# A change to a kernel

A Trainium2 kernel in raw Bass. Each change is traced through the code before it is run; then its result is given, and at the end why.

## The inputs

From the reference program:

~~~python
D_MODEL = 1024
BATCH = 1
SEQ = 512
DEPTH = 1
DEC_BATCH = 8
DEC_SEQ = 16
PAST_LEN = 512
CHUNK = 64
D_CONV = 1024
CONV_W = 3
N_RET_HEADS = 4
RET_DK = 256
RET_DV = 512
D_RET_QK = N_RET_HEADS * RET_DK
D_RET_V = N_RET_HEADS * RET_DV
D_FF = 2816
ROPE_BASE = 10000.0
LN_EPS = 1e-5
GN_EPS = 1e-6
ALPHA = (2 * DEPTH) ** 0.25
BETA = (8 * DEPTH) ** -0.25
SPLITS = (D_CONV, D_CONV, D_CONV, D_RET_QK, D_RET_QK, D_RET_V, D_RET_V, D_MODEL, D_MODEL)
D_IN = sum(SPLITS)
kernel_name = "hybrid_shortconv_retention_macaron_deepnorm_step"
_drawn_inputs = setup_inputs
def setup_inputs(seed: int = 0) -> dict:
    key = jax.random.key(seed)
    ks = jax.random.split(key, 24)
    f32 = jnp.float32
    def nrm(k, shape, scale):
        return jax.random.normal(k, shape, f32) * scale
    def gain(k):
        return 1.0 + nrm(k, (DEPTH, D_MODEL), 0.02)
    def bias(k):
        return nrm(k, (DEPTH, D_MODEL), 0.02)
    col_scale = jnp.concatenate([
        jnp.full((n,), BETA if i in (2, 5) else 1.0, f32) for i, n in enumerate(SPLITS)])
    return {
        "x_prompt": nrm(ks[0], (BATCH, SEQ, D_MODEL), 1.0),
        "x_sample": nrm(ks[1], (DEC_BATCH, DEC_SEQ, D_MODEL), 1.0),
        "cache_conv": nrm(ks[2], (DEPTH, DEC_BATCH, CONV_W - 1, D_CONV), 1.0),
        "state_ret": nrm(ks[3], (DEPTH, DEC_BATCH, N_RET_HEADS, RET_DK, RET_DV), 1.0),
        "ln1_g": gain(ks[4]),
        "ln1_b": bias(ks[5]),
        "ffn1_w_up": nrm(ks[6], (DEPTH, D_MODEL, 2 * D_FF), D_MODEL ** -0.5),
        "ffn1_w_down": nrm(ks[7], (DEPTH, D_FF, D_MODEL), BETA * D_FF ** -0.5),
        "w_in": nrm(ks[8], (DEPTH, D_MODEL, D_IN), D_MODEL ** -0.5) * col_scale,
        "conv_w": nrm(ks[9], (DEPTH, CONV_W, D_CONV), CONV_W ** -0.5),
        "w_conv_br": nrm(ks[10], (DEPTH, D_CONV, D_MODEL), BETA * D_CONV ** -0.5),
        "w_ret_br": nrm(ks[11], (DEPTH, D_RET_V, D_MODEL), BETA * D_RET_V ** -0.5),
        "w_out": nrm(ks[12], (DEPTH, D_MODEL, D_MODEL), BETA * D_MODEL ** -0.5),
        "ln2_g": gain(ks[13]),
        "ln2_b": bias(ks[14]),
        "ffn2_w_up": nrm(ks[15], (DEPTH, D_MODEL, 2 * D_FF), D_MODEL ** -0.5),
        "ffn2_w_down": nrm(ks[16], (DEPTH, D_FF, D_MODEL), BETA * D_FF ** -0.5),
        "ln3_g": gain(ks[17]),
        "ln3_b": bias(ks[18]),
    }
def setup_inputs(seed=0):
    import zlib
    import numpy as np
    out = dict(_drawn_inputs(seed))
    spreads = {}
    factors = {'ln2_g': 2.717, 'ln2_b': 2.836, 'ln3_g': 2.875, 'ln3_b': 2.903}
    for name, (base, spread) in spreads.items():
        noise = np.random.default_rng([zlib.crc32(name.encode()), seed]).standard_normal(out[name].shape)
        drawn = base * np.exp(spread * noise) if base else spread * noise
        out[name] = __import__('jax').numpy.asarray(drawn.astype(out[name].dtype))
    for name, factor in factors.items():
        out[name] = (out[name] * factor).astype(out[name].dtype)
    return out
~~~

## The kernel

This version passes the check below. Parts that the changes do not touch are left out, as marked.

~~~python
from contextlib import ExitStack
import concourse.bass as bass
import numpy as np
from concourse import mybir
D = 1024
NP, NS_, TS = 512, 8, 16
NT = NP + NS_ * TS
TT = NT // 128
PT = NP // 128
HALF = NT // 2
KT = D // 128
D_FF = 2816
# ... lines 13 to 15 left out
H, DK, DV = 4, 256, 512
# ... lines 17 to 26 left out
LEAD = 1
X_PIECES = [(half, range(k, k + 2)) for half in range(2) for k in range(0, KT, 2)]
NSPL = 3
FIRST_PARTS = [(0, (u,)) for u in range(4)] + [(j, us) for j in range(1, KT // 2) for us in ((0, 1, 2), (3,))]
FIRST_LOADS = [(0, 0, 2), (0, 2, 4)] + [(j, 0, 4) for j in range(1, KT // 2)]
# ... lines 32 to 38 left out
HEAD_BANKS = 62
# ... lines 40 to 77 left out
PROJECTIONS = [(what, j) for j, more in enumerate((("s0", "s1", "gc1"), ("s2", "s3", "gr1"), ("s4", "gc2", "gr2"),
# ... lines 79 to 84 left out
PROJ_BANKS = 2 * 4 + 3 * QUADS + 2 * TT * len(GROUPS) + 2 * TT + 2 * 4
HEADS_BANKS = PROJ_BANKS + 3 * len(PROJECTIONS) + 1 + 2 * 2 + 2 * KT
# ... lines 87 to 111 left out
    def __init__(self, at=0):
        self.at = at
# ... lines 114 to 117 left out
    def add(self, k=1):
        self.at += k
# ... lines 120 to 181 left out
def build_layer(nc, a):
# ... lines 183 to 185 left out
    with ctx:
# ... lines 187 to 206 left out
        ones = sb("ones", [128, HALF], f32r)
# ... lines 208 to 229 left out
        pu = Region(slab).take("pu", [128, 2, 3, HALF])
# ... lines 231 to 233 left out
        th, tl = fm.take("th", [128, 4, 4 * HALF], f32r), fm.take("tl", [128, 4, 4 * HALF], f32r)
        t32 = nc.alloc_sbuf_tensor_at("t32", [128, 4, 4 * HALF], f32, offset=fm.at - 4 * 16 * HALF)
# ... lines 236 to 241 left out
        x_first = Region(h_at).take("x_first", [128, 2, KT, HALF])
        ct = [nc.alloc_sbuf_tensor_at(f"ct{n}", [128, 4, NT], f32, offset=at + 4 * HALF)
              for n, at in enumerate((xh_at, xl_at))]
        def quad_tile(n):
            return ct[n][:, :, 0:HALF]
        pm = Region(h_at)
        ccbuf, cy = pm.take("ccbuf", [128, 4, HALF]), pm.take("cy", [128, 4, HALF])
        ctp = [pm.take(f"ctp{n}", [128, 4, HALF]) for n in range(2)]
# ... lines 250 to 259 left out
        ogh, ogl = om.take("ogh", [128, 4, NT], f32r), om.take("ogl", [128, 4, NT], f32r)
# ... lines 261 to 270 left out
        SC0 = [0, 512, 896, 1152, 1280]
# ... lines 272 to 275 left out
        on = Region(hm.at).take("on", [128, PT, DV])
# ... lines 277 to 279 left out
        sch, scl = hm.take("sch", [128, 1408], f32r), hm.take("scl", [128, 1408], f32r)
# ... lines 281 to 284 left out
        v4 = [sv.take(n, [128, DV], f32r) for n in ("v4h", "v4l")]
# ... lines 286 to 291 left out
        xt = Region(sums_at + 4 * 16 * HALF)
        xt.level_with(xh_at)
        t_at = [xt.at + 16 * HALF * n for n in range(4)]
# ... lines 295 to 309 left out
        def first_part(plain, beside, n):
            j, us = FIRST_PARTS[n]
            c = slice(256 * j, 256 * j + 256)
# ... lines 313 to 318 left out
        def load_of_part(n):
            j, us = FIRST_PARTS[n]
            return next(m for m, (i, u0, u1) in enumerate(FIRST_LOADS) if i == j and u0 <= us[0] < u1)
        ps = ctx.enter_context(nc.psum_tensor("ps", [128, 8, 512], f32))
# ... lines 323 to 336 left out
        psum_full, psum_free = sem("psum_full"), sem("psum_free")
# ... lines 338 to 357 left out
        head_ready = sem("head_ready")
        packed = sem("packed")
        keys_masked = sem("keys_masked")
        swish_sig_made, swish_made, swish_in, k4_made = (
            sem(n) for n in ("swish_sig_made", "swish_made", "swish_in", "k4_made"))
# ... lines 363 to 391 left out
        def pair(b):
            return ps[:, b:b + 2, 0:HALF]
# ... lines 394 to 397 left out
        def gated_parts(n):
            if n < 4:
                dp, pt = n // 2, n % 2
                dvs = slice(2 * dp, 2 * dp + 2)
# ... lines 402 to 404 left out
                return part(ogh), part(ogl), tmp, part(sg)
            return ogh[:, :, NP:NT], ogl[:, :, NP:NT], four(ogt[:, 0:512]), sg[:, :, NP:NT]
        U_V, U_K, U_SC, U_O0, U_OP, U_G = 0, 5, 10, 14, 15, 19
# ... lines 408 to 410 left out
        assert U_S0 + 8 == HEAD_BANKS
        def slot_free(engine, c):
# ... lines 413 to 416 left out
            elif c in FIRST_IN_DEAD:
                engine.wait_ge(psum_full, HEADS_BANKS + H * HEAD_BANKS)
            elif used_before(c):
                engine.wait_ge(chunk_used, used_before(c))
        def load_first(engine, n):
            j, u0, u1 = FIRST_LOADS[n]
            engine.dma_start(opening[:, j, u0:u1, :], a["opening"][j, :, u0:u1, :]).then_inc(first_loaded[n], 16)
        @block.sync
        def _(sync):
# ... lines 426 to 443 left out
            def load_x(n):
                half, ks = X_PIECES[n]
                f = slice(ks[0], ks[-1] + 1)
# ... lines 447 to 472 left out
                if not is_spilled(q):
                    return
                what, j = PROJECTIONS[q]
                if is_gate(q):
                    sync.wait_ge(gate_made, gates_made(q))
                    at = 2 * int(what[2])
                    dst = a["gate_c" if what[1] == "c" else "gate_r"][:, at:at + 2, :]
                elif is_swish(q):
                    sync.wait_ge(swish_made, swishes(q + 1))
                    (h0, m0), (h1, m1) = swish_tiles(int(what[1]))
                    dst = (a["swish"][h0, :, m0:m1 + 1, :] if h0 == h1 else
                           a["swish"][h0:h1 + 1, :, m0, :].rearrange("h p c -> p h c"))
                else:
                    sync.wait_ge(psum_free, PROJ_BANKS + 3 * (q + 1))
                    dst = a["qk"][j, "qk".index(what)]
                sync.dma_start(dst, tiles_of(ctp[q % 2])).then_inc(spilled[q % 2], 16)
            def projections():
                load(4)
                fourth = SECOND + FIRST_UNITS - 1
                sync.wait_ge(raw_loaded[slot_of(fourth)], 16 * loads_of_slot(fourth))
                sync.wait_ge(hi_loaded[slot_of(fourth)], 16 * high_loads_of_slot(fourth))
                for t0, t1 in ((0, EARLY), (EARLY, TT)):
                    sync.wait_ge(z_ready, t1)
                    sync.dma_start(a["z_scratch"][:, t0:t1, :], z[:, t0:t1, :]).then_inc(z_saved, 16)
                load(2)
                load_quad(1)
                load(1)
                sync.wait_ge(gate_made, 4)
                sync.dma_start(a["gate_c"][:, 0:2, :], yr[:, 0:2, :]).then_inc(gates_saved, 16)
                sync.dma_start(a["gate_r"][:, 0:2, :], yr[:, 2:4, :]).then_inc(gates_saved, 16)
                for q in range(1, len(PROJECTIONS)):
                    load_quad(1)
                    spill(q - 1)
                load(2)
                sync.wait_ge(conv_ready, KT)
                sync.wait_ge(gates_saved, 32)
                for p in range(2):
                    sync.wait_ge(spilled[p], 16 * spills(len(PROJECTIONS), p))
                for m in range(0, KT, 2):
                    sync.dma_start(yr[:, m:m + 2, :], a["gate_c"][:, m:m + 2, :]).then_inc(gate_c_in[m // 2], 16)
                sync.wait_ge(gate_made, GATES)
                sync.dma_start(a["gate_r"][:, 6:8, :], tiles_of(ccbuf)).then_inc(last_gates_saved, 16)
                load(KT - 3)
            def head_loads(i):
                load(HEAD_CHUNKS - 2)
                sync.wait_ge(psum_full, HEADS_BANKS + i * HEAD_BANKS + U_O0 + 1)
                for slot in range(4):
                    sync.dma_start(state[:, slot, :].rearrange("p (k e) -> p k e", k=2),
                                   dram_state("state_ret", 1, slot, i)).then_inc(state_in[slot], 16)
                sync.wait_ge(psum_full, HEADS_BANKS + i * HEAD_BANKS + U_OP + 1)
                sync.wait_ge(packed, i * 24 + 12)
                sync.dma_start(sg[:, 0:SWISH_TILES, :], a["swish"][i]).then_inc(swish_in, 16)
            ffn(0)
            projections()
            for i in range(H - 1):
                head_loads(i)
                load(2)
            head_loads(H - 1)
            sync.wait_ge(last_gates_saved, 16)
            sync.wait_ge(mix_saved, 16 * 4)
            sync.wait_ge(psum_full, HEADS_BANKS + (H - 1) * HEAD_BANKS + U_T)
            for n in range(KT // 2):
                ms = slice(2 * n, 2 * n + 2)
                sync.dma_start(gate_r[:, ms, :], a["gate_r"][:, ms, :]).then_inc(gate_r_in[n], 16)
                sync.dma_start(mix[:, ms, :], a["mix"][:, ms, :]).then_inc(mix_in[n], 16)
                if n in (0, 2):
                    load(1)
            load(KT)
            sync.wait_ge(merged_ready, KT)
            for slot in range(4):
                sync.wait_ge(state_out[slot], 32 * H)
            load_quad(2)
            load_quad(2)
            ffn(1)
            for t in range(ADDED, TT - 1):
                sync.wait_ge(y_done, t - ADDED + 1)
                sync.dma_start(y_rows(t), y[:, t, :]).then_inc(y_out, 16)
            sync.wait_ge(y_done, TT - ADDED + 1)
            sync.dma_start(cols(1, 512, y_rows(TT - 1)), cols(1, 512, y[:, TT - 1, :])).then_inc(y_out, 16)
            assert (ck.at, qk.at) == (CHUNKS, sum(QUAD_COUNT))
        @block.gpsimd
        def _(pool):
            ck, hk, qk = Count(FIRST_HI), Count(FIRST_HI), Count()
            def high(n):
                while hk.at < min(n, CHUNKS):
                    c = hk.at
                    r = slot_of(c)
                    if c not in BY_ACT:
                        slot_free(pool, c)
                        pool.dma_start(w_hi(r), a["weights"][c]).then_inc(hi_loaded[r], 16)
                    hk.add()
            def low():
                c = ck.at
                high(c + 1)
                r = slot_of(c)
                pool.wait_ge(raw_loaded[r], 16 * loads_of_slot(c))
                if c in BY_ACT:
                    pool.wait_ge(hi_made, BY_ACT.index(c) + 1)
                else:
# ... lines 572 to 656 left out
        def _(pe):
# ... lines 658 to 665 left out
            def mm3(out, lhs, rhs, start, stop, adds=False):
                mm(out, lhs[1], rhs[0], start, False, adds)
                mm(out, lhs[0], rhs[1], False, False, adds)
                return mm(out, lhs[0], rhs[0], False, stop, adds)
            def bank(n=1):
                b = bk.at % 8
                if bk.past(8):
                    pe.wait_ge(psum_free, bk(n - 8))
                bk.add(n)
                return b
# ... lines 676 to 681 left out
            def idle_products(n, b):
                for _ in range(n):
                    mm(ps[:, b, 0:HALF], ones[:, 0:128], ones[:, :], True, True)
            def unit(w_of, x_hi, x_lo, kts, x_wait=None):
                b = bank(2)
                for half in range(2):
                    c = slice(half * HALF, (half + 1) * HALF)
                    for k in range(kts):
                        if x_wait:
                            x_wait(half, k)
                        last = mm3(ps[:, (b + half) % 8, 0:HALF], w_of(k), (x_hi[:, k, c], x_lo[:, k, c]),
                                   k == 0, k == kts - 1)
                    last.then_inc(psum_full, 1)
            def by_halves(own, w_ofs, x, kts, before_half, chunk_each=False, before_unit=None,
                          before_k=None):
                for half in range(2):
                    before_half(half)
                    c = slice(half * HALF, (half + 1) * HALF)
                    for u, w_of in enumerate(w_ofs):
                        if before_unit:
                            before_unit(half, u)
                        for k in range(kts):
                            if before_k:
                                before_k(half, u, k)
                            last = mm3(ps[:, (own + 2 * u) % 8 + half, 0:HALF], w_of(k),
                                       (x[0][:, k, c], x[1][:, k, c]), k == 0, k == kts - 1)
                        if half == 1:
                            last.then_inc(psum_full, 2)
                            owed[0] = chunk_each
# ... lines 711 to 714 left out
            def natural(n_chunks, l_hi, l_lo, before=None, led=None):
                b0 = bk.at - LEAD if led is not None else bk.at
                def product(s, k, t):
                    if k == 0:
                        bank()
                    tok, kk = slice(t * 128, (t + 1) * 128), k % 2
                    last = mm3(ps[:, (b0 + t) % 8, :], (l_hi[:, k, tok], l_lo[:, k, tok]),
                               (cols(kk, 512, w_hi(s)), cols(kk, 512, w_lo(s))),
                               k == 0, k == 2 * n_chunks - 1)
                    if k == 2 * n_chunks - 1:
                        last.then_inc(psum_full, 1)
# ... lines 726 to 734 left out
            def out_products():
                b0 = bk.at
                done = {}
                def product(s, half, k, t):
                    at = last_bank(t, half)
                    n = done[t, half] = done.get((t, half), 0) + 1
                    if n == 1:
                        pe.wait_ge(psum_free, b0 + at - 7)
                    tok, kk = slice(t * 128, (t + 1) * 128), k % 2
                    last = mm3(ps[:, (b0 + at) % 8, :], (xh[:, k, tok], xl[:, k, tok]),
                               (cols(kk, 512, w_hi(s)), cols(kk, 512, w_lo(s))), n == 1, n == KT)
                    if n == KT:
                        last.then_inc(psum_full, 1)
# ... lines 748 to 769 left out
            def last_products(b0, bank_of, freed):
                done = {(t, 0): 2 for t in range(LEAD)}
                def product(s, half, k, t):
                    n = done[t, half] = done.get((t, half), 0) + 1
                    if n == 1:
                        pe.wait_ge(psum_free, b0 + freed(t, half))
                    tok, kk = slice(t * 128, (t + 1) * 128), k % 2
                    last = mm3(ps[:, (b0 + bank_of(t, half)) % 8, :], (hh[:, k, tok], hl[:, k, tok]),
                               (cols(kk, 512, w_hi(s)), cols(kk, 512, w_lo(s))), n == 1, n == 4)
                    if n == 4:
                        last.then_inc(psum_full, 1)
# ... lines 781 to 823 left out
            def first_down():
                slots, b0 = [], bk.at
                def product(n, t, k):
                    tok = slice(t * 128, (t + 1) * 128)
                    last = mm3(ps[:, (b0 + n * TT + t) % 8, :], (hh[:, k, tok], hl[:, k, tok]),
                               (cols(k, 512, w_hi(slots[n])), cols(k, 512, w_lo(slots[n]))), k == 0, k == 1)
                    if k == 1:
                        last.then_inc(psum_full, 1)
                wide = [(0, t) for t in range(TT)] + [(1, t) for t in range(8 - TT)]
                for k in range(2):
                    pe.wait_ge(h_ready, hr(k + 1))
                    for n, t in wide:
                        if k == 0:
                            if t == 0:
                                slots.append(chunk())
                            bank()
# ... lines 840 to 842 left out
                for t in range(8 - TT, TT):
                    bank()
# ... lines 845 to 847 left out
            def lead_down():
                pe.wait_ge(h_ready, hr(2))
                s = chunk()
                for t in range(LEAD):
                    b, tok = bank(), slice(t * 128, (t + 1) * 128)
                    for kk in range(2):
                        mm3(ps[:, b, :], (hh[:, kk, tok], hl[:, kk, tok]),
                            (cols(kk, 512, w_hi(s)), cols(kk, 512, w_lo(s))), kk == 0, False)
                return s
            def product(bank_at, slot, x, start):
                for k in range(4):
                    last = mm3(ps[:, bank_at, 0:HALF], (cols(k, 128, wqh[:, slot, :]), cols(k, 128, wql[:, slot, :])),
                               (x[0][:, k, :], x[1][:, k, :]), start and k == 0, k == 3, adds=not start)
                return last
            first_half, second_half = slice(0, HALF), slice(HALF, NT)
# ... lines 863 to 867 left out
            def first_product(n):
                pe.wait_ge(quad_ready, operand(n, A11))
                roles[n] = bank_roles(bank(3))
                bk.add(banks_of(n) - 3)
                product(roles[n][0], SLOT[A11], b11, True).then_inc(chain_full, 1)
            def quad(n):
# ... lines 874 to 905 left out
                product(w, SLOT[S4], b22, False).then_inc(psum_full, banks_of(n))
                return led
            def opening_units():
                own = bk.at
                bk.add(2 * FIRST_UNITS)
                def products(u, half, k, passes):
                    w, x, c = (w_hi(slot_of(u)), w_lo(slot_of(u))), (xh, xl), slice(half * HALF, (half + 1) * HALF)
                    for w_part, x_part in passes:
                        last = mm(ps[:, (own + 2 * u + half) % 8, 0:HALF], cols(k, 128, w[w_part]),
                                  x[x_part][:, k, c], k == 0 and (w_part, x_part) == passes[0] and start[0],
                                  k == KT - 1 and (w_part, x_part) == (0, 0))
                    return last
# ... lines 918 to 921 left out
                for k in range(2):
                    products(0, 0, k, ((0, 0),))
                start[0] = False
                pe.wait_ge(first_low, 1)
                for k in range(2):
                    products(0, 0, k, ((1, 0),))
                start[0] = True
                pe.wait_ge(first_hi, 1)
                for k in range(2):
                    products(1, 0, k, ((0, 0),))
                start[0] = False
                pe.wait_ge(x_ready, 1)
                for k in range(2):
                    products(0, 0, k, ((0, 1),))
                pe.wait_ge(first_low, 2)
                for k in range(2):
                    products(1, 0, k, ((1, 0), (0, 1)))
                start[0] = True
                for n, (j, us) in enumerate(FIRST_PARTS):
# ... lines 941 to 944 left out
                    for u in us:
                        for k in range(2 * j, 2 * j + 2):
                            products(u, 0, k, all_three)
                for u in range(FIRST_UNITS):
                    ck.add()
                    for k in range(KT):
                        if u == 0 and k % 2 == 0:
                            pe.wait_ge(x_ready, KT // 2 + k // 2 + 1)
                        last = products(u, 1, k, all_three)
                    last.then_inc(psum_full, 2)
# ... lines 955 to 979 left out
            def to_T(pieces):
                for t, q in pieces:
                    b = bank()
# ... lines 983 to 988 left out
                    for k in range(4):
                        last = nc.tensor.transpose(cols(k, 128, ps[:, transposed_bank(b, t, q), :]),
                                                   cols(4 * q + k, 128, z[:, t, :]), ident[:, :])
                        if owed[0]:
                            owed[0] = False
                            last.then_inc(chunk_used, 1)
                    last.then_inc(psum_full, 1)
# ... lines 996 to 999 left out
            def first_units():
                own, kept = bk.at, (zr.at - EARLY) * 2
                used = []
                def products(u, half, k, which, start, stop):
                    s, c = used[u], slice(half * HALF, (half + 1) * HALF)
                    w_part, x_part = which
                    w_of, x_of = (w_hi(s), w_lo(s))[w_part], (xh, xl)[x_part]
                    return mm(ps[:, (own + 2 * u + half) % 8, 0:HALF], cols(k, 128, w_of), x_of[:, k, c], start, stop)
# ... lines 1008 to 1020 left out
                for q in range(2):
                    ks = range(4 * q, 4 * q + 4)
                    pe.wait_ge(x_high, kept + HIGHS_BEFORE[q])
                    for k in ks:
                        products(0, 0, k, (0, 0), k == 0, False)
# ... lines 1026 to 1028 left out
                    for k in ks:
                        products(0, 0, k, (0, 1), False, False)
                assert chunk() == s0
                for k in range(KT):
                    products(0, 0, k, (1, 0), False, k == KT - 1)
                for u in range(1, FIRST_UNITS - 1):
# ... lines 1035 to 1039 left out
                    for k in range(KT):
                        products(u, 0, k, (1, 0), k == 0, False)
                        products(u, 0, k, (0, 1), False, False)
                        products(u, 0, k, (0, 0), False, k == KT - 1)
# ... lines 1044 to 1046 left out
                pe.wait_ge(x_kept, kept + 3)
                for k in range(KT):
                    products(u, 0, k, (0, 0), k == 0, False)
                    products(u, 0, k, (0, 1), False, False)
                late_tiles()
                assert chunk() == s
                for k in range(KT):
                    products(u, 0, k, (1, 0), False, k == KT - 1)
                for u in range(FIRST_UNITS):
                    pe.wait_ge(x_kept, kept + 2 * EARLY + u + 1)
                    for k in range(KT):
                        if u == 0 and k % 4 == 0:
                            pe.wait_ge(x_low, kept + 2 * EARLY + (TT - EARLY) * (k // 4 + 1))
                        products(u, 1, k, (1, 0), k == 0, False)
                        products(u, 1, k, (0, 1), False, False)
                        last = products(u, 1, k, (0, 0), False, k == KT - 1)
                    last.then_inc(psum_full, 2)
                    owed[0] = True
            def transposed(srcs, done=True):
                b = bank()
                for k, src in enumerate(srcs):
                    last = nc.tensor.transpose(cols(k, 128, ps[:, b, :]), src, ident[:, :])
                    if owed[0]:
                        owed[0] = False
                        last.then_inc(chunk_used, 1)
                last.then_inc(psum_full, 1)
            def head_wait():
                hd.add()
                pe.wait_ge(head_ready, hd())
            def state_products(group, slots):
                for bb in slots:
                    kc.add()
                    pe.wait_ge(keys_masked, kc())
                    for d in range(2):
                        b = bank()
                        last = mm(ps[:, b, :], km[:, bb, d * 128:(d + 1) * 128],
                                  vp[:, bb, :], True, True)
                    last.then_inc(psum_full, 2)
            def cross(group, i):
                b = bank()
                for bb in range(4):
                    pe.wait_ge(state_in[bb], i * 48 + 16 * (group + 1))
                for d in range(2):
                    for bb in range(4):
                        rows = slice(32 * bb, 32 * bb + 32)
                        last = mm(ps[rows, b, :], qx[:, 2 * group + d, rows], cols(d, DV, state[:, bb, :]),
# ... lines 1093 to 1098 stand in the diff
                head_wait()
                for t in range(TT):
                    transposed([rot[:, k, t * 128:(t + 1) * 128] for k in range(2)])
                for j in range(TT):
                    if j != 4:
                        b = bank()
                    at, q0, n = (0, j * 128, NP - j * 128) if j < 3 else ((j - 3) * 256, (j - 1) * 128, 256)
                    kt = slice(j * 128, (j + 1) * 128)
                    for d in range(2):
                        last = mm3(ps[:, b, at:at + n], (kh[:, d, kt], kl[:, d, kt]),
                                   (qh[:, d, q0:q0 + n], ql[:, d, q0:q0 + n]), d == 0, d == 1)
                    if j != 3:
                        last.then_inc(psum_full, 1)
# ... lines 1112 to 1120 stand in the diff
                        last = mm3(ps[:, b, :], (sch[:, c:c + 128], scl[:, c:c + 128]),
                                   (vh[:, j, :], vl[:, j, :]), j == 0, j == t)
                    last.then_inc(psum_full, 1)
                assert bk.at - u0 == U_G
                unit_of_chunk()
                bk.add()
                assert bk.at - u0 == U_O1
                assert cross(1, i) == samples
                pe.wait_ge(psum_free, u0 + U_G)
                for dp in range(2):
                    for t in range(0, PT, 2):
                        transposed([cols(2 * dp + k, 128, on[:, t + n, :]) for n in range(2) for k in range(2)])
                assert bk.at - u0 == U_SP
                for d in range(2):
                    b = bank()
                    c = slice(d * 128, (d + 1) * 128)
                    for j in range(PT):
                        last = mm3(ps[:, b, :], (knh[:, j, c], knl[:, j, c]), (vh[:, j, :], vl[:, j, :]),
                                   j == 0, j == PT - 1)
                    last.then_inc(psum_full, 1)
                    if d == 0:
                        assert bk.at - u0 == U_T5
                        pe.wait_ge(psum_free, u0 + U_T + 1)
                        transposed([cols(k, 128, on5[:, :]) for k in range(4)])
                assert bk.at - u0 == U_S1A
                state_products(1, (0, 1))
                assert bk.at - u0 == U_OUT
                for m in range(4):
                    s = chunk()
# ... lines 1150 to 1157 stand in the diff
                    owed[0] = True
                    if m == 0:
                        state_products(1, (2, 3))
                state_products(0, range(4))
            def projections():
                first_units()
                assert bk.at == PROJ_BANKS
                for q in range(len(PROJECTIONS)):
                    quad(PROJ + q)
                unit_of_chunk()
                unit_of_chunk(zh, zl, lambda half, k: pe.wait_ge(conv_ready, k + 1))
                for _ in range(KT - 1):
                    unit_of_chunk(zh, zl)
            ffn(True)
            pe.wait_ge(consts_in, 32)
            begin_stage()
            projections()
            assert bk.at == HEADS_BANKS
            for i in range(H):
                head(i)
            out_products()
            begin_stage()
            ffn(False)
            assert ck.at == CHUNKS
        @block.scalar
        def _(act):
            bk, root, ad, sn, hi, kept = (Count() for _ in range(6))
            roles, merged = {}, {}
            def result(ins):
                ad.add()
                ins.then_inc(act_done, 1)
            def copy(out, in_, **kw):
                return nc.scalar.activation(out, in_, ACT.Copy, **kw)
            def full(n=1):
                b = bk.at % 8
                bk.add(n)
                act.wait_ge(psum_full, bk())
                return b
            def ln_load(k):
                act.dma_start(lng[:, :], a[f"ln{k}_g"].to_broadcast([128, D])).then_inc(ln_in, 16)
                act.dma_start(lnb[:, :], a[f"ln{k}_b"].to_broadcast([128, D])).then_inc(ln_in, 16)
            def quad_hi_part(n, what):
                act.wait_ge(quad_loaded[2 * (n % NQRAW) + (what != A11)], 16 * (n // NQRAW + 1))
                if what == S12:
                    act.wait_ge(later_sums, 2 * n + 1)
                if what == S3:
# ... lines 1204 to 1209 left out
            def chain_copy(n, product, out, **kw):
                act.wait_ge(chain_full, chained(n, product))
                copy(out, ps[:, roles[n][0], 0:HALF], **kw).then_inc(chain_copied, 1)
# ... lines 1213 to 1332 left out
            def high_part(t, q, b):
                part = slice(4 * q, 4 * q + 4), slice(t * 128, (t + 1) * 128)
                copy(xh[:, part[0], part[1]], four(ps[:, b, :])).then_inc(x_high, 1)
            def natural_part(t, q, b):
                part = slice(4 * q, 4 * q + 4), slice(t * 128, (t + 1) * 128)
# ... lines 1338 to 1340 left out
            def to_T(pieces):
# ... lines 1342 to 1344 left out
                for n, piece in enumerate(HIGH_ORDER if early else pieces):
                    act.wait_ge(psum_full, at + pieces.index(piece) + 1)
# ... lines 1347 to 1359 left out
            for n, (half, ks) in enumerate(X_PIECES):
                c, f = slice(half * HALF, (half + 1) * HALF), slice(ks[0], ks[-1] + 1)
# ... lines 1362 to 1436 left out
            def head(i):
                u0 = bk.at
# ... lines 1439 to 1446 left out
                for t in range(TT):
                    b = full()
                    result(copy(vh[:, t, :] if t < PT else v4[0][:, :], ps[:, b, :]))
# ... lines 1450 to 1455 left out
                act.wait_ge(psum_free, u0 + U_K)
                pack(vp, 0, v4[0])
                pack(vp, 1, v4[1])
                pack(vp, 2, v4[0])
# ... lines 1460 to 1464 left out
                bk.add(U_G - U_SC)
                def gate(half):
                    b = full()
                    result(nc.scalar.activation(cols(half, HALF, sg[:, SWISH_TILES, :]), ps[:, b, 0:HALF], ACT.Sigmoid))
# ... lines 1469 to 1486 left out
                state_store(i, 1, (0, 1), u0 + U_S1A)
                act.wait_ge(psum_free, u0 + U_S1A)
# ... lines 1489 to 1492 left out
                act.wait_ge(psum_full, u0 + U_S1B + 4)
                masked_keys(0)
                state_store(i, 1, (2, 3), u0 + U_S1B)
# ... lines 1496 to 1500 left out
                state_store(i, 0, range(4), u0 + U_S0)
                bk.add(u0 + HEAD_BANKS - bk.at)
# ... lines 1503 to 1516 left out
            act.wait_ge(psum_full, bk(EARLY))
# ... lines 1518 to 1563 left out
        def _(dve):
            bk, ad, st, hr, zr, root, lo, xc = (Count() for _ in range(8))
            V = nc.vector
            def step(ins):
                st.add()
                ins.then_inc(dve_step, 1)
            def after():
                dve.wait_ge(dve_step, st())
            def full(n=1):
                b = bk.at % 8
                bk.add(n)
                dve.wait_ge(psum_full, bk())
# ... lines 1576 to 1581 left out
            def split(hi, lo, x):
                step(V.tensor_copy(hi, x))
                after()
# ... lines 1585 to 1601 left out
            def x_sum(stage, n):
                def quarter(k, half):
                    return (xin[:, k:k + 4, half * HALF:(half + 1) * HALF] if stage else x_first[:, half, k:k + 4, :])
# ... lines 1605 to 1659 left out
            def conv_prompt(j, m):
                u, y, c = tile(ccbuf, m), tile(cy, m), 2 * j + m
                after()
                dve.wait_ge(conv_made, j)
                step(V.tensor_scalar(y[:, 0:NP], u[:, 0:NP], conv_weight(2, c), None, ALU.mult))
                for n in (1, 0):
                    late = 2 - n
                    after()
                    step(V.scalar_tensor_tensor(out=y[:, late:NP], in0=u[:, 0:NP - late], scalar=conv_weight(n, c),
                                                in1=y[:, late:NP], op0=ALU.mult, op1=ALU.add))
            def conv_sample(j):
# ... lines 1671 to 1673 left out
                after()
                for u, y, old, c in parts:
                    step(V.tensor_scalar(y, u, conv_weight(2, c), None, ALU.mult))
                for n in (1, 0):
                    late = 2 - n
                    after()
# ... lines 1680 to 1683 left out
                for n in (1, 0):
                    after()
# ... lines 1686 to 1692 left out
            def after_projection(q):
# ... lines 1694 to 1705 left out
                if what == "cb":
                    after()
# ... lines 1708 to 1710 left out
            def quad(n):
# ... lines 1712 to 1727 left out
                if projects:
                    after()
                    if q and spills(q, q % 2):
                        dve.wait_ge(spilled[q % 2], 16 * spills(q, q % 2))
                elif m % 2:
                    after()
                elif m:
                    dve.wait_ge(h_summed, m // 2)
                tt(c[:, 3, :], pu[:, n % 2, 2, :], ps[:, w, 0:HALF], ALU.subtract).then_inc(c22_made, 1)
# ... lines 1737 to 1745 left out
                tt(c[:, 0:2, :], pu[:, n % 2, 0:2, :], ps[:, y:y + 2, 0:HALF], ALU.add).then_inc(psum_free, banks_of(n))
# ... lines 1747 to 1759 left out
            def rotate(raw_tile):
                after()
# ... lines 1762 to 1765 left out
                after()
                step(tt(rot[:, 0, :], rope[:, 0, :], rot[:, 0, :], ALU.subtract))
                step(tt(rot[:, 1, :], rope[:, 1, :], rot[:, 1, :], ALU.add))
                after()
# ... lines 1770 to 1870 left out
            def inv_of_root(c0, c1):
# ... lines 1872 to 1874 left out
                after()
                step(tt(t, inv, inv, ALU.mult))
                after()
                step(tt(t, t, rt[:, 0, c0:c1], ALU.mult))
                after()
                step(V.tensor_scalar(t, t, -0.5, 1.5, ALU.mult, ALU.add))
                after()
                step(tt(inv, inv, t, ALU.mult))
                after()
# ... lines 1884 to 1886 left out
            def inv_deviation(tiles):
                after()
                for t in tiles:
                    step(V.bn_aggr(mv[:, t, :], stats[:, t, :]))
                after()
                inv_root(tiles[0], tiles[-1] + 1, LN_EPS / ALPHA ** 2)
            def scale_and_shift(tiles, parts=((slice(0, D), z_ready),)):
                for t in tiles:
                    for c, ready in parts:
                        step(V.scalar_tensor_tensor(out=z[:, t, c], in0=z[:, t, c], scalar=mv[:, t, 0:1],
                                                    in1=lng[:, c], op0=ALU.subtract, op1=ALU.mult))
                        after()
                        V.scalar_tensor_tensor(out=z[:, t, c], in0=z[:, t, c], scalar=rt[:, 2, t:t + 1],
                                               in1=lnb[:, c], op0=ALU.mult, op1=ALU.add).then_inc(ready, 1)
            def end_stage(k, scale, residual=z):
# ... lines 1902 to 1920 left out
                scale_and_shift(early[2:], ((slice(0, D // 2), half_ready), (slice(D // 2, D), z_ready)))
# ... lines 1922 to 1939 left out
            def last_norm(scale):
                b0 = bk.at
                def summed(half, t):
                    full()
                    zt = cols(half, 512, z[:, t, :])
                    V.scalar_tensor_tensor(out=zt, in0=ps[:, (b0 + final_bank(t, half)) % 8, :], scalar=scale, in1=zt,
# ... lines 1946 to 1955 left out
                def inv_deviation_of(tiles):
                    c = slice(tiles[0], tiles[-1] + 1)
# ... lines 1958 to 1962 left out
                    after()
                    if len(tiles) == 1:
                        step(V.scalar_tensor_tensor(out=t, in0=inv, scalar=inv, in1=v, op0=ALU.mult, op1=ALU.mult))
                    else:
                        step(tt(t, inv, inv, ALU.mult))
                        after()
                        step(tt(t, t, v, ALU.mult))
                    after()
                    step(V.scalar_tensor_tensor(out=inv, in0=t, scalar=3.0, in1=inv, op0=ALU.subtract, op1=ALU.mult))
                    after()
# ... lines 1973 to 1988 left out
                for t in range(ADDED, TT - 1):
                    scale_and_bias(t, (slice(0, D),))
# ... lines 1991 to 1994 left out
                scale_and_bias(TT - 1, (slice(0, 512), slice(512, D)))
# ... lines 1996 to 1999 left out
            def to_T(pieces):
                early = pieces is EARLY_PIECES
                at = bk.at
                for t, q in LOW_ORDER if early else pieces:
# ... lines 2004 to 2006 left out
                    dve.wait_ge(psum_full, at + n + 1)
                    dve.wait_ge(x_high, highs(xc(), (t, q)))
                    part = slice(4 * q, 4 * q + 4), slice(t * 128, (t + 1) * 128)
# ... lines 2010 to 2025 left out
            for n, (half, ks) in enumerate(X_PIECES):
                c, f = slice(half * HALF, (half + 1) * HALF), slice(ks[0], ks[-1] + 1)
# ... lines 2028 to 2032 left out
            ffn(0)
            end_stage(1, 0.5 / ALPHA)
            projections()
            step(V.memset(vp[96:128, :, :].bitcast(f32), 0.0))
            step(V.memset(kp[96:128, :, :].bitcast(f32), 0.0))
            def normalise(b, c, out, freed=1):
                V.tensor_scalar(out, ps[:, b, :], mv[:, c, 0:1], rt[:, 2, c:c + 1],
                                ALU.subtract, ALU.mult).then_inc(psum_free, freed)
            def signal_head():
                after()
                V.memset(rt[:, 3, 5:6], 0.0).then_inc(head_ready, 1)
            def gated(n):
                b = full()
                _, _, tmp, silu = gated_parts(n)
                if n < 4:
                    tt(tmp, ps[:, b, :].rearrange("p (t k r) -> p t k r", t=2, k=2), silu,
                       ALU.mult).then_inc(psum_free, 1)
                else:
                    tt(tmp, four(ps[:, b, :]), silu, ALU.mult).then_inc(psum_free, 1)
            def gated_lo(n):
                act_result()
                hi, lo, tmp, _ = gated_parts(n)
                step(tt(lo, tmp, hi.bitcast(f32), ALU.subtract))
            def head(i):
                u0 = bk.at
                if i:
                    query(i)
                rotate(k_raw)
                split(kh[:, :, :], kl[:, :, :], rot[:, :, :]).then_inc(head_ready, 1)
                for t in range(TT):
                    b = full()
                    act_result()
                    hi, lo = (vh[:, t, :], vl[:, t, :]) if t < PT else (v4[0][:, :], v4[1][:, :])
                    tt(lo, ps[:, b, :], hi.bitcast(f32), ALU.subtract).then_inc(psum_free, 1)
                bk.add(U_SC - U_K)
                def decayed(j, c0, n, at, more=0):
                    return tt(sc[:, SC0[j]:SC0[j] + n], ps[:, (u0 + U_SC + min(j, 3)) % 8, c0:c0 + n],
                              ht[:, at:at + n], ALU.mult)
                def scores_split(c0, c1):
                    step(V.tensor_copy(sch[:, c0:c1], sc[:, c0:c1]))
                    after()
                    return tt(scl[:, c0:c1], sc[:, c0:c1], sch[:, c0:c1].bitcast(f32), ALU.subtract)
                full()
                step(decayed(0, 0, NP, HT_S))
                full()
                step(decayed(1, 0, NP - 128, HT_S))
# ... lines 2079 to 2085 stand in the diff
                step(decayed(3, 128, 128, HT_S))
                bk.add()
                decayed(4, 384, 128, HT_M).then_inc(psum_free, 5)
                dve.wait_ge(psum_free, bk())
                after()
                scores_split(SC0[2], SC0[4] + 128).then_inc(head_ready, 1)
                for t in (PT, *range(PT)):
                    hi, lo = (knh[:, t, :], knl[:, t, :]) if t < PT else (k4[0][:, :], k4[1][:, :])
                    last = split(hi, lo, kd[:, t, :])
                    if t == PT:
                        last.then_inc(k4_made, 1)
                    else:
                        step(last)
                banks = []
                for c in range(PT):
                    banks.append(full())
                    step(V.bn_stats(stats[:, c, 0:6], ps[:, banks[c], :]))
                after()
                V.memset(rt[:, 3, 0:1], 0.0)
                for c in range(PT):
                    step(V.bn_aggr(mv[:, c, :], stats[:, c, 0:6]))
                after()
                inv_root(0, PT, GN_EPS)
                for c in range(PT):
                    normalise(banks[c], c, on[:, c, :])
                for half in range(2):
                    act_result()
                    s, b = cols(half, HALF, sg[:, SWISH_TILES, :]), full()
                    tt(s, ps[:, b, 0:HALF], s, ALU.mult).then_inc(psum_free, 1)
                dve.wait_ge(swish_in, 16 * (i + 1))
                bk.add(2)
                b5 = (bk.at - 1) % 8
                dve.wait_ge(psum_full, bk())
                step(V.bn_stats(stats[:, 5, 0:6], ps[:, b5, :]))
                after()
                V.memset(rt[:, 3, 5:6], 0.0)
                step(V.bn_aggr(mv[:, 5, :], stats[:, 5, 0:6]))
                after()
                ask_root(5, 6, GN_EPS)
                gated(0)
                inv_of_root(5, 6)
                normalise(b5, 5, on5[:, :], 2)
                gated(1)
                dve.wait_ge(psum_free, bk(-1))
                gated_lo(0)
                after()
# ... lines 2132 to 2138 stand in the diff
                    dve.wait_ge(sp_out, i * 16)
                def kept_product(d):
                    b = full()
                    V.tensor_copy(sp[:, d, :], ps[:, b, :]).then_inc(psum_free, 1)
                kept_product(0)
                after()
                gated(4)
                gated_lo(3)
                signal_head()
                kept_product(1)
                gated_lo(4)
                signal_head()
                def new_state(slots, loads):
                    for slot in slots:
                        dve.wait_ge(state_in[slot], i * 48 + 16 * loads)
                        for d in range(2):
                            b = full()
                            s = cols(d, DV, state[:, slot, :])
                            V.scalar_tensor_tensor(out=s, in0=s, scalar=ht[:, HT_G:HT_G + 1], in1=ps[:, b, :],
                                                   op0=ALU.mult, op1=ALU.add).then_inc(psum_free, 1)
                new_state((0, 1), 2)
                def branch(m):
                    b = full(2)
                    if i:
                        ins = tt(two(yr[:, m, :]), pair(b), two(yr[:, m, :]), ALU.add)
                    else:
                        ins = V.tensor_copy(two(yr[:, m, :]), pair(b))
                    ins.then_inc(psum_free, 2)
                    added[m] = bk()
                def merge(m):
                    if m % 2 == 0:
                        dve.wait_ge(gate_r_in[m // 2], 16)
                        dve.wait_ge(mix_in[m // 2], 16)
                    dve.wait_ge(psum_free, added[m])
                    step(tt(yr[:, m, :], yr[:, m, :], gate_r[:, m, :], ALU.mult))
                    after()
                    tt(yr[:, m, :], yr[:, m, :], mix[:, m, :], ALU.add).then_inc(merged_sum, 1)
                def merge_lo(m):
                    dve.wait_ge(merged_hi, m + 1)
                    tt(xl[:, m, :], yr[:, m, :], xh[:, m, :].bitcast(f32), ALU.subtract).then_inc(merged_ready, 1)
                added = {}
                if i == 0:
                    dve.wait_ge(mix_saved, 16 * 4)
                branch(0)
                branch(1)
                new_state((2, 3), 2)
# ... lines 2185 to 2231 left out
    half = DK // 2
# ... lines 2233 to 2238 left out
def quad_chunks(ffn1_up, w_in, ffn2_up):
# ... lines 2240 to 2249 left out
    for w, pairs in ((ffn1_up, ffn_columns), (w_in, columns), (ffn2_up, ffn_columns)):
        for cs in pairs:
            for rows in (slice(0, D // 2), slice(D // 2, D)):
# ... lines 2253 to 2292 left out
    for half in range(2):
# ... lines 2294 to 2296 left out
def kernel(x_prompt, x_sample, cache_conv, state_ret, ln1_g, ln1_b, ffn1_w_up, ffn1_w_down, w_in, conv_w,
# ... lines 2298 to 2305 left out
    ins = {
        "x_T": x.T.reshape(KT, 128, 2, HALF).transpose(1, 2, 0, 3),
# ... lines 2308 to 2342 left out
~~~

## The check

Each version is built for the chip and then run in the instruction-level simulator with its race detector on. The run must end, and the outputs must be finite and agree with the reference within bounds. A version can fail by a data race, a semaphore race, a deadlock, NaN or inf, wrong values, a read of memory that it has not written, or a refusal by the build. The simulator fills memory that was never written with NaN and refuses most reads of bytes that still belong to an earlier tile.

## Change 1, to the kernel above

~~~diff
--- before.py
+++ after.py
@@ -1093,6 +1093,25 @@
                                   (group, d) == (0, 0), True, adds=(group, d) != (0, 0))
                 last.then_inc(psum_full, 1 + group)
                 return b
+            def first_branch_units(w_ofs):
+                b0 = bk.at
+                bk.add(4)
+                def products(u, half, ks):
+                    c = slice(half * HALF, (half + 1) * HALF)
+                    for k in ks:
+                        last = mm3(ps[:, (b0 + 2 * u + half) % 8, 0:HALF], w_ofs[u](k),
+                                   (ogh[:, k, c], ogl[:, k, c]), k == 0, k == 3)
+                    return last
+                for ks in ((0, 1), (2, 3)):
+                    head_wait()
+                    for u in range(2):
+                        if ks[0] == 0:
+                            pe.wait_ge(psum_free, b0 + 2 * u + 1 - 8)
+                        products(u, 0, ks)
+                head_wait()
+                pe.wait_ge(psum_free, b0 + 4 - 8)
+                for u in range(2):
+                    products(u, 1, range(4)).then_inc(psum_full, 2)
             def head(i):
                 u0 = bk.at
                 natural(4, xh, xl)
@@ -1112,9 +1131,11 @@
                 assert bk.at - u0 == U_O0
                 samples = cross(0, i)
                 head_wait()
-                c = slice(SC0[4], SC0[4] + 128)
-                mm3(ps[:, samples, :], (sch[:, c], scl[:, c]), (v4[0][:, :], v4[1][:, :]), False, True, True)
                 for t in range(PT):
+                    if t == 2:
+                        head_wait()
+                        c = slice(SC0[4], SC0[4] + 128)
+                        mm3(ps[:, samples, :], (sch[:, c], scl[:, c]), (v4[0][:, :], v4[1][:, :]), False, True, True)
                     b = bank()
                     for j in range(t + 1):
                         c = SC0[j] + (t - j) * 128
@@ -1150,8 +1171,7 @@
                     w_ofs = [lambda k, u=u: (cols(2 * k + u, 128, w_hi(s)), cols(2 * k + u, 128, w_lo(s)))
                              for u in range(2)]
                     if m == 0:
-                        bank(4)
-                        by_halves(bk.at - 4, w_ofs, (ogh, ogl), 4, lambda half: head_wait())
+                        first_branch_units(w_ofs)
                     else:
                         for w_of in w_ofs:
                             unit(w_of, ogh, ogl, 4)
@@ -2079,7 +2099,8 @@
                 act_result(TT)
                 V.memset(mv[:, TT, 0:1], 0.0).then_inc(psum_free, TT)
                 after()
-                step(scores_split(0, SC0[2]))
+                dve.wait_ge(psum_free, u0 + U_SC)
+                scores_split(0, SC0[2]).then_inc(head_ready, 1)
                 full()
                 step(decayed(2, 0, 256, HT_S))
                 full()
@@ -2132,7 +2153,7 @@
                 gated(2)
                 dve.wait_ge(psum_free, bk(-1))
                 gated_lo(1)
-                after()
+                signal_head()
                 gated(3)
                 gated_lo(2)
                 if i:
~~~

### Trace

1. Hunks in order.
 - PE `first_branch_units`: four banks by `bk.add(4)`, waits on `head_ready` and `psum_free`, reads `ogh`/`ogl`, adds to `psum_full`.
 - PE `head`: the `samples` mm3 (reads `sch`, `scl`, `v4`) moves from before the `PT` loop to `t == 2`, behind an extra `head_wait()`.
 - PE `m == 0`: `bank(4)` and `by_halves` give way to the new function.
 - DVE: `scores_split(0, SC0[2])` stops being a `step`; it gets a `psum_free` wait and adds to `head_ready`.
 - DVE: the `after()` ahead of `gated(3)` becomes `signal_head()`.

2. Do the `head_ready` counts agree? Printed signals per head: the k split, first `scores_split`, second `scores_split`, `signal_head` after `gated_lo(1)`, after `gated_lo(3)`, after `gated_lo(4)`: six. Printed PE waits: one before the transposes, one after `cross(0, i)`, one at `t == 2`, two in the `ks` loop, one before half 1: six. The earlier form had four and four. For head 0 the values are 1 to 6, for head 3 they are 19 to 24. All increments come from DVE, in program order. Balanced.

3. Bank offsets by hand. U_SC = 10..13, `samples` 14, O products 15..18, gate 19 and 20, a skipped 21, `cross(1)` 22 (same slot as 14 mod 8), gated transposes 23..26, kept d0 27, on5 transpose 28, kept d1 29, state 30..33, U_OUT = 34. Then 34..37, 38..41, 42..53, and 54 + 8 = 62 = HEAD_BANKS, so the layout is consistent.

4. Are the branch banks free when written? With b0 = u0+34, u = 0 waits for `b0 + 1 - 8` = u0+27, which needs `gated(3)` (bank 26, the former user of that slot). For u = 1 it is u0+29, which needs `gated(4)` (bank 28). Half 1 waits for u0+30, which needs `kept_product(1)` and so covers slots 27 and 29. DVE issues kept 0, `gated(4)`, kept 1 in that order, so each count names the right release. DVE's `new_state` reads 30..33, the other four slots, so there is no bank collision.

5. Are the `ogh`/`ogl` parts ready? Half 0 is tokens 0..319. The prompt parts pair `dp` with k tiles 2dp, 2dp+1, so ks (0,1) needs parts 0 and 1, and ks (2,3) needs parts 2 and 3. The first signal follows `gated_lo(1)`, and `signal_head` starts with `after()`, which covers that step; `gated_lo` has itself taken `act_result()` for the high part. The second follows `gated_lo(3)`, the third `gated_lo(4)`, before half 1 touches tokens from 512 on. The removed `after()` survives inside `signal_head`, so `gated(3)` is still held behind `gated_lo(1)`.

6. Accumulation in the new function: start falls only at k == 0, stop only at k == 3. Between the two `ks` passes the open groups of u = 0 and u = 1 lie in banks b0 and b0+2. The Trainium skill's PSUM page makes clearing local to one bank and its quadrants, so neither group destroys the other. Each half-1 unit adds 2 to `psum_full`, 4 in all, as `branch(0)` and `branch(1)` expect. `owed[0] = True` follows as before.

7. Early O products. Head signal 2 promises `sch`/`scl` columns 0..895. t = 0 reads column 0; t = 1 reads 128 and 512; t = 2 first reads 896 (`SC0[2]`), after the extra wait. `vl` comes from DVE instructions that add to `psum_free`; `dve.wait_ge(psum_free, u0 + U_SC)` needs all ten V and K releases, and the next five only follow from `decayed(4, ...)`, later in DVE order. So `vl` is complete before signal 2. Banks 15 and 16 are slots 7 and 0 against slots 2..5 that DVE has not yet released (taking 8 as slot 0). t = 3 reuses slot 2 after signal 3, and its `bank()` needs u0+11. Nothing collides.

8. Does dropping `step` hurt? `scl` columns 0..895 are consumed by PE through `head_ready`, and DVE gets back to `on` only after `psum_full` of the O banks, which PE raises after that wait. Closed by that round trip.

9. Who else relied on the old place of the `samples` product? It no longer precedes t = 0, so every consumer of `psum_full` at U_OP + 1 deserves a look. `sync` has one: `sync.wait_ge(psum_full, HEADS_BANKS + i * HEAD_BANKS + U_OP + 1)`, `sync.wait_ge(packed, i * 24 + 12)`, then `sync.dma_start(sg[:, 0:SWISH_TILES, :], a["swish"][i])`. U_OP + 1 = 16 is the increment of product t = 0.

10. What did that pair protect? ACT runs `pack(vp, 0, v4[0])`, `pack(vp, 1, v4[1])`, `pack(vp, 2, v4[0])` first; three packs at four each would make the 12 of a head's 24. That reads as "v4 has been packed". The other reader of `v4` is the `samples` mm3, which used to stand between U_O0 + 1 (raised by `cross(0)`) and U_OP + 1. Together the two waits say exactly that every reader of `v4` is finished, so the load of `sg` evidently lands on the bytes of `v4`. The declarations of `sv` and `sg` and the body of `pack` are left out, so this overlap is inferred from the two printed waits, not from addresses. `vh` and `sch` cannot be the reason, since t = 1..3 still read them after U_OP + 1.

11. Replay for head 0 after the change. DVE raises signal 2; PE runs t = 0 and `psum_full` reaches u0+16; packs are counted 12. `sync` may start its DMA into `sg` now. PE still has t = 1, the wait for signal 3 (DVE must do `decayed(2)`, `decayed(3)`, `decayed(4)` and the second split), and only then the mm3 reading `v4[0]`, `v4[1]`. No printed wait of `sync` orders its write behind that read: `state_in` comes earlier, and `swish_in` is merely what the load raises. PE does not wait on `swish_in` either. The in-order matmuls help only if the awaited increment follows the read, and here it precedes it. The same holds for heads 1 to 3.

12. Weighing. Counts, branch banks, operand readiness and the early prompt products hold. The remaining fault is the swish load released by t = 0 while the delayed sample product has still to read `v4`; it is unordered on every schedule, and overwritten `v4` would also spoil sample outputs. The forecast is a data race in SBUF, resting on the inferred overlap of `sg` and `v4`.

Verdict before the run: it fails with a data race (chance of passing: 12 in 100).

### Result

The version failed with a data race.

~~~text
RaceCondition: Single-core race (core 0)
WRITE(sg_108) without proper synchronization with prior op READ(v4h_106) which is PE instruction #6044, but this WRITE is only synchronized with PE instructions through #6035. The current op is SDMA packets on HWDGE queue of SP (qSPDynamicHW) engines 0,1,2,3,4,5,6,7,8,9,10,11,12,13,14,15 (#188 on engine 0).
Prior Instruction I-8565 :  PE Matmult out=[dt.float32@ps_set+1024:[[4096, 128], [1, 512]]] in=[dt.float32r@v4h_106_set:[[512, 128], [1, 512]], dt.float32r@sch_101_set+1280:[[1408, 128], [1, 128]]] start_tensor_calc=False stop_tensor_calc=True tile_size=(128, 128) tile_position=(0, 0) 
Current Instruction I-487 :  SP DMACopy wait:S[packed]>=12 out=[dt.float32@sg_108_set:[[2560, 128], [1, 1920]]] in=[dt.float32@swish_scratch_set:[[1920, 128], [1, 1920]]] queue=qSPDynamicHW mode=Copy oob_is_err=True cce_op=AluOpType.bypass single_packet=False ant_dge_precooked=True  update:S[swish_in]+=16
~~~

## Trying a fix

Steps 9 to 11 found it: PE #6044 is the delayed samples product reading `v4h_106`, and the `swish_in` DMA into `sg_108` is synchronized only through #6035. The wait must count an increment after that read; `t == 2` gives the first, U_OP + 3.

~~~diff
--- before.py
+++ after.py
@@ -520,5 +520,5 @@
                     sync.dma_start(state[:, slot, :].rearrange("p (k e) -> p k e", k=2),
                                    dram_state("state_ret", 1, slot, i)).then_inc(state_in[slot], 16)
-                sync.wait_ge(psum_full, HEADS_BANKS + i * HEAD_BANKS + U_OP + 1)
+                sync.wait_ge(psum_full, HEADS_BANKS + i * HEAD_BANKS + U_OP + 3)
                 sync.wait_ge(packed, i * 24 + 12)
                 sync.dma_start(sg[:, 0:SWISH_TILES, :], a["swish"][i]).then_inc(swish_in, 16)
~~~

With `cross(0, i)` reaching U_OP, products 0, 1 and 2 reach U_OP + 3, and the last follows all three passes over `v4`. No deadlock should arise: that product needs DVE's second split, while `swish_in` is awaited only after the O statistics. All four heads use this line. The remaining risk is a second race in the new branch order or in left-out aliases; the printed counts and bank releases agree, so passing is likely. Chance of passing: 88 in 100.

The patched version passed the check.

The run confirms that waiting for `U_OP + 3` removes the race in all four heads and that no other fault shows in the simulator; the patched version was not run on a chip. The patch cures the fault: the awaited increment follows the read of `v4`. All of change 1 stays. What it gives up is overlap: the swish load can no longer start after t = 0, but has to wait for t = 1 and t = 2 as well.

## Why change 1 failed

The deciding rule comes from the code and the message: an increment orders only what precedes it. Before the change, the sample `mm3` was issued ahead of t = 0, so the increment to `U_OP + 1` also proved the read of `v4` over. The Trainium skill's TensorE page says that matmuls complete in program order, which makes the later count a sound proof. A chip could be harmed too (not run): no printed wait keeps the DMA from overwriting `v4` before PE reads it.

The trace in hindsight. The forecast was right. One claim was inexact: step 10 calls the sample `mm3` the other reader of `v4`, but DVE also reads `v4[0]` in `tt(lo, ps[:, b, :], hi.bitcast(f32), ALU.subtract)`; ACT waits for that instruction's `psum_free` before it packs, so the conclusion stands. Steps 9 to 11 decided it: they asked what the `U_OP + 1` wait stood for once the sample `mm3` moved. Step 10 rested on left-out declarations and on the unseen body of `pack`; the message settles the overlap of `sg` with `v4h`, while `v4l` is not named. The patched version keeps the counts, the new branch function and the place of the sample `mm3` at `t == 2`, and its run showed no fault in the simulator in what steps 2 to 8 examine. What step 11 says of heads 1 to 3 was not seen to fail, since the failing run stopped at head 0.

To carry over. When an instruction moves later in its engine's order, check every wait elsewhere for a count that used to be raised after it and is now raised before it, above all one that releases a DMA into memory that shares bytes with the instruction's operands.
